# A change to a kernel

A Trainium2 kernel in raw Bass. Each change is traced through the code before it is run; then its result is given, and at the end why.

## The inputs

From the reference program:

~~~python
D_MODEL = 1024
BATCH = 1
SEQ = 1024
DEPTH = 2
N_A_LAYERS = DEPTH // 2
N_B_LAYERS = DEPTH - N_A_LAYERS
CHUNK = 128
GMLP_WIDTH = 2 * D_MODEL
GMLP_GROUPS = 8
N_HEADS = 16
HEAD_DIM = D_MODEL // N_HEADS
D_FF = 4 * D_MODEL
Q_BLOCK = 128
MOD_INIT = 0.5
EPS = 1e-6
kernel_name = "yoco_gmlp_stickbreaking_hybrid"
_drawn_inputs = setup_inputs
def setup_inputs(seed: int = 0) -> dict:
    key = jax.random.key(seed)
    ks = jax.random.split(key, 20)
    D = D_MODEL
    W = GMLP_WIDTH
    def nrm(k, shape, s):
        return jax.random.normal(k, shape, jnp.float32) * s
    return {
        "x": nrm(ks[0], (BATCH, SEQ, D), 1.0),
        "c": nrm(ks[1], (BATCH, D), 1.0),
        "mod_w": nrm(ks[2], (DEPTH, D, 6 * D), MOD_INIT * D ** -0.5),
        "mod_b": nrm(ks[3], (DEPTH, 6 * D), 0.02),
        "norm_g": 1.0 + nrm(ks[4], (DEPTH, 2, D), 0.02),
        "mlp_w_up": nrm(ks[5], (DEPTH, D, D_FF), D ** -0.5),
        "mlp_w_down": nrm(ks[6], (DEPTH, D_FF, D), D_FF ** -0.5),
        "a_w_in": nrm(ks[7], (N_A_LAYERS, D, 2 * W), D ** -0.5),
        "a_v_norm_g": 1.0 + nrm(ks[8], (N_A_LAYERS, W), 0.02),
        "a_w_spatial": nrm(ks[9], (N_A_LAYERS, GMLP_GROUPS, CHUNK, CHUNK), CHUNK ** -0.5),
        "a_b_spatial": 1.0 + nrm(ks[10], (N_A_LAYERS, GMLP_GROUPS, CHUNK), 0.02),
        "a_w_out": nrm(ks[11], (N_A_LAYERS, W, D), W ** -0.5),
        "kv_mod_w": nrm(ks[12], (D, 2 * D), MOD_INIT * D ** -0.5),
        "kv_mod_b": nrm(ks[13], (2 * D,), 0.02),
        "kv_norm_g": 1.0 + nrm(ks[14], (D,), 0.02),
        "kv_w": nrm(ks[15], (D, 2 * D), D ** -0.5),
        "k_norm_g": 1.0 + nrm(ks[16], (HEAD_DIM,), 0.02),
        "b_w_q": nrm(ks[17], (N_B_LAYERS, D, D), D ** -0.5),
        "q_norm_g": 1.0 + nrm(ks[18], (N_B_LAYERS, HEAD_DIM), 0.02),
        "b_w_out": nrm(ks[19], (N_B_LAYERS, D, D), D ** -0.5),
    }
def setup_inputs(seed=0):
    import zlib
    import numpy as np
    out = dict(_drawn_inputs(seed))
    spreads = {}
    factors = {'norm_g': 2.775,
     'a_v_norm_g': 8.0,
     'a_b_spatial': 7.583,
     'kv_mod_b': 6.496,
     'kv_norm_g': 8.0,
     'k_norm_g': 8.0,
     'q_norm_g': 8.0}
    for name, (base, spread) in spreads.items():
        noise = np.random.default_rng([zlib.crc32(name.encode()), seed]).standard_normal(out[name].shape)
        drawn = base * np.exp(spread * noise) if base else spread * noise
        out[name] = __import__('jax').numpy.asarray(drawn.astype(out[name].dtype))
    for name, factor in factors.items():
        out[name] = (out[name] * factor).astype(out[name].dtype)
    return out
~~~

## The kernel

This version passes the check below. Parts that the changes do not touch are left out, as marked.

~~~python
import numpy as np
from contextlib import ExitStack
import concourse.bass as bass
from concourse import mybir
F32 = mybir.dt.float32
F32R = mybir.dt.float32r
ACT = mybir.ActivationFunctionType
ALU = mybir.AluOpType
AX = mybir.AxisListType
P = 128
D = 1024
S = 1024
KT = D // P
HALF = S // 2
W = 2 * D
# ... lines 16 to 18 left out
FF = 4 * D
# ... lines 20 to 24 left out
UPS = FF // P
PAIRS = UPS // 2 - 2
# ... lines 27 to 32 stand in the diff
T_M0 = T_G + W // P
T_KV_V = T_M0 + 2 * (FF // P)
# ... lines 35 to 40 left out
MODS = 14 * KT
MOD_FIRST = 2 * KT
MROWS = P // 4
NORMS = ((SH1A, SC1A), (SH2A, SC2A), (SHKV, SCKV), (SH1B, SC1B), (SH2B, SC2B))
# ... lines 45 to 49 left out
U_K = U_KV_V + 4 * NCHUNK
# ... lines 51 to 70 left out
        u0, j = (U_M1, t - T_M1) if t >= T_M1 else (U_M0, t - T_M0)
# ... lines 72 to 79 left out
    u0 = U_K + KT * stage
# ... lines 81 to 83 left out
def freed(u):
    return u - (U_U - 3)
# ... lines 86 to 104 left out
PIECES = [(k, part, min((KT - b) * P - part * HALF, HALF)) for k, b in enumerate(STRIPS)
# ... lines 106 to 114 left out
class Count:
    def __init__(self, c, s=0, i=None):
        self.c, self.s, self.i = c, (s if i is not None else 0), i
    def __add__(self, n):
        return Count(self.c + n, self.s, self.i)
    def __sub__(self, n):
        return self + (-n)
    def __mul__(self, n):
        return Count(self.c * n, self.s * n, self.i)
    def __floordiv__(self, n):
        assert self.s % n == 0
        return Count(self.c // n, self.s // n, self.i)
    def __mod__(self, n):
        assert self.s % n == 0
        return self.c % n
    @property
    def v(self):
        if self.i is None or self.s == 0:
            return self.c
        return self.i * self.s + self.c
# ... lines 135 to 138 left out
def count_of(m, p, per, n):
    return (p + PAIRS * m) * per + n
def build(nc, xT, cT, wt, modw, crow, modb, ng, vg, qkg, spw, spb, out):
    with ExitStack() as ctx:
        sem_names = """
# ... lines 144 to 146 left out
            sel_ok cc_ok vss_zero m0_rows m0_kept m0_cols crow_ok mod_red mod_vec av_done sq_done s_added col_full
            rs_sqrt rs_rec diag_ok rs_full rs_kept t_done h_hi h_lo v_gelu v_sq v_ss v_gain v_rms v_rstd ws_mask
# ... lines 149 to 155 stand in the diff
        def at(name, shape, dt, off):
            return nc.alloc_sbuf_tensor_at(name, shape, dt, offset=base + off)
        KB = 1024
        RX, RB, RH, RR, RW, RC = 0, 32 * KB, 96 * KB, 160 * KB, 192 * KB, 200 * KB
# ... lines 160 to 162 left out
        W_HI = at("W_HI", [P, 8, RING * P], F32R, RR)
        W_LO = at("W_LO", [P, 8, RING * P], F32R, RR + 16 * KB)
# ... lines 165 to 176 left out
        MODV = small("MODV", MODS)
# ... lines 178 to 184 left out
        EPSC = small("EPSC", 1)
# ... lines 186 to 194 left out
        TN = at("TN", [P, KT, S], F32, RH + 32 * KB)
        SCR = at("SCR", [P, KT, S], F32, RH)
# ... lines 197 to 203 left out
        V = at("V", [P, NCHUNK, W], F32, RB)
        UZ_HI = [at(f"UZ_HI{e}", [P, 4, S], F32R, RH + 32 * KB * e) for e in range(2)]
# ... lines 206 to 216 stand in the diff
        WY_LO = at("WY_LO", [P, 4, P], F32R, RX + 26 * KB)
        HRAW = [at("HRAW0", [P, 4, S], F32, RH), at("HRAW1", [P, 4, S], F32, RH + 16 * KB)]
        HRAWX = at("HRAWX", [P, 4, S], F32, RX + 16 * KB)
# ... lines 220 to 232 left out
        KOUT = [at("KOUTA", [P, 2, S], F32R, RB + 48 * KB), at("KOUTB", [P, 2, S], F32R, RB + 24 * KB)]
# ... lines 234 to 237 left out
        RQ = at("RQ", [P, KT * 2 * KT], F32, RC + 64)
# ... lines 239 to 251 left out
        COLS = PS[:, 5, 0:KT]
# ... lines 253 to 255 left out
        def acc(slot):
            return PS[:, 2 * slot:2 * slot + 2, :]
# ... lines 258 to 262 left out
        HIDD = nc.dram_tensor("hid_scratch", [UPS, P, S], F32).ap()
# ... lines 264 to 274 left out
        def load_raw(sp, n):
            if n.i is not None or n.c >= 4:
                sp.wait_ge(sem["w_lo"], tiles_cut(n - 2).v)
            if n.i is None and 2 <= n.c < 4:
                sp.dma_start(RAW0[:, n % 2, :], wt[n.c]).then_inc(sem[f"raw_in{n.c}"], 16)
            else:
                sp.dma_start(RAW[:, n % 2, :], wt[n.v]).then_inc(sem[f"raw_in{n % 2}"], 16)
        def load_mod(sp, j):
            if j.i is not None or j.c >= 1:
                sp.wait_ge(sem["mod_red"], j.v)
            else:
                sp.wait_ge(sem["crow_ok"], 1)
            sp.dma_start(MODRAW[:], modw[(j + MOD_FIRST).v]).then_inc(sem["mod_in"], 16)
# ... lines 288 to 292 left out
                act.wait_ge(sem["acc_full"], read_before(n).v)
            act.activation(ring_view(W_HI, n), raw_view(n), ACT.Copy).then_inc(sem["w_hi"], 1)
        def cut_lo(dve, n):
            dve.wait_ge(sem["w_hi"], tiles_cut(n).v)
            dve.tensor_tensor(ring_view(W_LO, n), raw_view(n), ring_view(W_HI, n).bitcast(F32),
                              ALU.subtract).then_inc(sem["w_lo"], 1)
        def mod_reduce(dve, j):
            dve.wait_ge(sem["mod_in"], ((j + 1) * 16).v)
            m = j + MOD_FIRST
            dve.scalar_tensor_tensor(MODRAW[:], MODRAW[:], 1.0, flat(CROW), ALU.mult, ALU.mult,
                                     accum_out=MODA[:, bass.ds(m.v, 1)]).then_inc(sem["mod_red"], 1)
        def half_of(k):
            return slice(k * HALF, (k + 1) * HALF)
        def block_pair(x, b, kh):
# ... lines 307 to 309 left out
            hi, lo = (W_HI, W_LO) if x else (WX_HI, WX_LO)
            return hi[:, k, b * P:(b + 1) * P], lo[:, k, b * P:(b + 1) * P]
        BLOCK_AT = {A1: (0, 0), S2: (1, 0), S1: (1, 1), S3: (2, 0), S4: (2, 1), A22: (3, 0)}
        def block_of(x, b):
            if b == A1:
                hi, lo = (W_HI, W_LO) if x else (WX_HI, WX_LO)
                return hi[:, :, 0:P], lo[:, :, 0:P]
            return block_pair(x, *BLOCK_AT[b])
        def raw_block(f, kh):
            return RAW[:, f, :].rearrange("p (k c) -> p k c", k=8)[:, 4 * kh:4 * kh + 4, :]
        def h_block(kh, half):
            k = slice(4 * kh, 4 * kh + 4)
            return H_HI[:, k, half_of(half)], H_LO[:, k, half_of(half)]
# ... lines 323 to 334 stand in the diff
            return ap.rearrange("p k c -> p (k c)")
        block = ctx.enter_context(nc.Block())
        @block.sync
        def _(sp):
# ... lines 339 to 397 left out
            def mlp(m, mods):
                r, s, t0, u0 = MLPS[m]
                sp.wait_ge(sem["acc_free"], freed(u0 - 1))
                sp.dma_start(XD[:], X[:]).then_inc(sem["x_spilled"], 16)
                load_raw(sp, Count(t0 + 5))
                for i in range(4):
# ... lines 404 to 411 stand in the diff
                        sp.wait_ge(sem["h_made"], count_of(m, p, 4, order + 1).v)
                    sp.dma_start(HIDD[tile, :, half_of(half)], HS[p % 2][:, c, :]
                                 ).then_inc(sem[f"hs_out{p % 2}"], 16)
                def load_pair(p):
# ... lines 416 to 461 stand in the diff
                        sp.wait_ge(sem["hid_lo"], (g * 4 + UPS * m + 4).v)
                        load_hid(g + 2, e)
# ... lines 464 to 474 left out
            sp.wait_ge(sem["acc_free"], freed(U_KV_V - 1))
            sp.dma_start(XD[:], X[:]).then_inc(sem["x_spilled"], 16)
# ... lines 477 to 480 left out
                sp.wait_ge(sem["acc_free"], freed(U_KV_V + u))
# ... lines 482 to 496 left out
                    sp.wait_ge(sem["acc_free"], freed(U_K + c))
# ... lines 498 to 514 left out
                    sp.wait_ge(sem["x_spilled"], 32)
# ... lines 516 to 521 left out
                    sp.wait_ge(sem["acc_full"], U_O)
# ... lines 523 to 555 left out
                sp.wait_ge(sem["acc_free"], freed(U_M1 + 60 + k))
# ... lines 557 to 559 left out
        def _(pool):
# ... lines 561 to 571 left out
            pool.memset(VSS[:], 0.0).then_inc(sem["vss_zero"], 1)
# ... lines 573 to 622 stand in the diff
            pool.memset(BLK[0:HD, 0:1], 1.0).then_inc(sem["consts"], 1)
# ... lines 624 to 629 left out
            pool.wait_ge(sem["acc_full"], U_O)
# ... lines 631 to 633 left out
            def head(h, b, before):
                for k in range(KT):
# ... lines 636 to 640 left out
                    pool.tensor_tensor(A[b][:, STRIP[t]:STRIP[t] + w], KEEP[k % 4][:, 0:w], KEEP[k % 4][:, 1:w + 1],
                                       ALU.subtract).then_inc(sem["a_ok"], 1)
            for b in range(4):
                head(Count(b), b, None)
# ... lines 645 to 651 stand in the diff
            act.wait_ge(sem["consts"], 2)
            def square(s, q, u, src, direct):
                if u is not None:
                    act.wait_ge(sem["acc_free"], freed(u))
                if direct is not None:
                    act.activation(direct, src, ACT.Square).then_inc(sem["sq_done"], 1)
# ... lines 658 to 667 left out
            def rms_root(s, half):
                act.wait_ge(sem["col_full"], 2 * s + half + 1)
                act.activation(RSC[:, 4 * half:4 * half + 4], COLS[:, 4 * half:4 * half + 4], ACT.Sqrt,
                               bias=EPSC[:, 0:1], scale=1.0 / D).then_inc(sem["rs_sqrt"], 1)
            def hi_piece(r, i):
                half, k = piece_at(r, i)
                sh = NORMS[r][0] + k
                act.wait_ge(sem["t_done"], 16 * r + i + 1)
                act.activation(H_HI[:, k, half_of(half)], TN[:, k, half_of(half)], ACT.Identity,
                               bias=MODV[:, sh:sh + 1]).then_inc(sem["h_hi"], 1)
# ... lines 678 to 705 left out
                act.wait_ge(sem["acc_full"], (u + U_V + 1).v)
# ... lines 707 to 765 left out
                act.wait_ge(sem["acc_full"], (u + 1).v)
# ... lines 767 to 788 left out
                act.wait_ge(sem["acc_full"], u + 1)
# ... lines 790 to 810 left out
            act.wait_ge(sem["acc_full"], gate_unit(3, 0))
            last_narrow(1, 1, gate_unit(3, 0), T_M0)
# ... lines 813 to 819 stand in the diff
                        f = int(b == A22)
# ... lines 821 to 827 stand in the diff
                    act.wait_ge(sem["product"], count_of(m, p, PRODUCTS, 1).v)
                    act.activation(HS[x][:, 0, :], PS[:, PRODUCT_BANK[0], :], ACT.Copy).then_inc(sem["s_kept"], 1)
# ... lines 830 to 880 stand in the diff
                with act.Fori(0, PAIRS // 2 - 2) as i:
# ... lines 882 to 891 left out
                                act.wait_ge(sem["acc_full"], (g * KT + u0 + 4).v)
# ... lines 893 to 896 left out
                        act.wait_ge(sem["acc_full"], u0 + 4 + 6 * KT)
# ... lines 898 to 913 left out
                act.wait_ge(sem["acc_full"], U_K + c + 1)
# ... lines 915 to 990 left out
            act.wait_ge(sem["acc_full"], U_O)
# ... lines 992 to 1028 left out
        def _(dve):
            dve.sem_inc(sem["acc_free"], 2)
# ... lines 1031 to 1052 left out
                                         ).then_inc(sem["t_done"], 1)
            def lo_piece(r, i):
# ... lines 1055 to 1060 stand in the diff
            def pieces(r, first, stop):
                scale_piece(r, first)
# ... lines 1063 to 1170 left out
                dve.tensor_tensor(z, acc(u % 2)[:, 0, 0:2 * P], z, ALU.mult).then_inc(sem["acc_free"], 1)
# ... lines 1172 to 1199 left out
                dve.wait_ge(sem["acc_full"], (u + 1).v)
                dve.wait_ge(sem["acc_free"], freed(u - 1).v)
                dve.scalar_tensor_tensor(X[:, k, :], flat(acc(u % 2)), MODV[:, gate + k:gate + k + 1], X[:, k, :],
                                         ALU.mult, ALU.add).then_inc(sem["acc_free"], 1)
            def add_x_pair(u, k, gate, half):
                dve.wait_ge(sem["acc_full"], u + 1)
                dve.wait_ge(sem["acc_free"], freed(u - 1))
# ... lines 1207 to 1210 left out
                y.then_inc(sem["acc_free"], 1)
# ... lines 1212 to 1215 left out
                                  ALU.subtract).then_inc(sem["acc_free"], 1)
# ... lines 1217 to 1263 left out
            cut_lo(dve, Count(T_G + 15))
            last_narrow(1, 1, gate_unit(3, 0), G1A, T_M0, T_M0 - 4,
# ... lines 1266 to 1296 stand in the diff
                def combine(p, x, n, after, bank, a, c):
                    dve.wait_ge(sem["product"], count_of(m, p, PRODUCTS, after).v)
                    if n == 1:
                        dve.wait_ge(sem["s_kept"], count_of(m, p, 1, 1).v)
# ... lines 1301 to 1354 stand in the diff
                        mod_reduce(dve, p // 2 * 3 + 49)
                    block_cut(p + 1, 1 - x, S4)
                    block_cut(p + 1, 1 - x, A22)
                    c12(p, x)
                    c21(p, x)
# ... lines 1360 to 1378 stand in the diff
                        pair(Count(2 + x, 2, i), x)
# ... lines 1380 to 1406 stand in the diff
                    for j in range(4):
                        down(Count(7), 1, False, j, False)
# ... lines 1409 to 1414 left out
                dve.wait_ge(sem["acc_full"], U_KV_V + u + 1)
                if u >= 2:
                    dve.wait_ge(sem[f"vs_out{u % 2}"], 16 * (u // 2))
                dve.tensor_copy(VST[:, u % 2, :, :], src).then_inc(sem["acc_free"], 1)
# ... lines 1419 to 1438 left out
                dve.wait_ge(sem["acc_full"], U_K + c + 1)
                dve.wait_ge(sem["kq_sq"], c + 1)
                dve.tensor_copy(KRAW[:, c % 2, :], flat(acc((U_K + c) % 2))).then_inc(sem["acc_free"], 1)
# ... lines 1442 to 1469 left out
                                         ).then_inc(sem["acc_free"], 1)
# ... lines 1471 to 1481 left out
                    dve.wait_ge(sem["acc_full"], U_K + 6)
                    dve.wait_ge(sem["rs_kept"], 2)
                if c == KT:
                    dve.wait_ge(sem["acc_full"], U_K + KT)
# ... lines 1486 to 1565 left out
        def _(pe):
# ... lines 1567 to 1587 left out
                pe.wait_ge(sem["acc_free"], freed(u - 2).v)
# ... lines 1589 to 1595 left out
                mm.then_inc(sem["acc_full"], 1)
# ... lines 1597 to 1600 left out
                    pe.wait_ge(sem["acc_free"], freed(u + i - 2).v)
# ... lines 1602 to 1608 left out
                            pe.wait_ge(sem["h_lo"], piece + 8 * half + k + 1)
# ... lines 1610 to 1612 left out
                            mm.then_inc(sem["acc_full"], 1)
                        if x % 4 == 3:
                            at_quarter(i, x // 4)
            def narrow_halved(n, u, m_hi, m_lo, ready, s):
                for i in range(8):
# ... lines 1618 to 1621 left out
                    pe.wait_ge(sem["acc_free"], freed(u + i - 2).v)
# ... lines 1623 to 1629 left out
                        if (i, m) == (5, 0):
                            spread(s, 0)
# ... lines 1632 to 1642 stand in the diff
                        for k in range(4):
                            if ready is not None and m == 0 and half == 0:
                                ready(k)
                            mm = three(PS[:, 2 * slot + half, :], W_HI[:, 2 * k + m, s * P:(s + 1) * P],
                                       W_LO[:, 2 * k + m, s * P:(s + 1) * P], m_hi[:, k, sl], m_lo[:, k, sl],
                                       k == 0, k == 3)
                    mm.then_inc(sem["acc_full"], 1)
            def token_unit(n, chunk, slot, piece=None):
                s, sl, dst = n % RING, slice(chunk * CHUNK, (chunk + 1) * CHUNK), PS[:, 2 * slot, 0:2 * P]
                for k in range(8):
                    if piece is not None:
                        pe.wait_ge(sem["h_lo"], piece + 8 * (chunk // 4) + k + 1)
                    hi, lo = W_HI[:, k, s * P:(s + 2) * P], W_LO[:, k, s * P:(s + 2) * P]
# ... lines 1656 to 1658 left out
                mm.then_inc(sem["acc_full"], 1)
# ... lines 1660 to 1688 left out
                pe.wait_ge(sem["h_lo"], FIRST_PIECES.index((0, k)) + 1)
# ... lines 1690 to 1696 left out
                        mm.then_inc(sem["acc_full"], 1)
# ... lines 1698 to 1704 left out
                    pe.wait_ge(sem["h_lo"], 16)
# ... lines 1706 to 1739 left out
                    pe.wait_ge(sem["acc_free"], freed(U_U + u - 2))
# ... lines 1741 to 1749 left out
                        pe.wait_ge(sem["acc_free"], freed(u - 2).v)
# ... lines 1751 to 1753 left out
                pe.wait_ge(sem["acc_free"], freed(u - 2))
# ... lines 1755 to 1758 left out
                mm.then_inc(sem["acc_full"], 1)
            pe.wait_ge(sem["acc_free"], freed(U_G - 1))
# ... lines 1761 to 1767 left out
                                 (lambda k: pe.wait_ge(sem["acc_free"], freed(turn_unit(q, k)))) if j == 0 else None)
                    uz_turn(q + 1, j)
            narrow_halved(Count(T_G + 12), Count(gate_unit(3, 0)), UZ_HI[1], UZ_LO[1],
                          lambda k: pe.wait_ge(sem["acc_free"], freed(turn_unit(3, k))), 1)
# ... lines 1772 to 1778 left out
            def mlp(m):
                r, s, t0, u0 = MLPS[m]
                quad(Count(t0), Count(u0), H_HI, H_LO, 16 * r, second_half(s))
                def product(n, w, h):
# ... lines 1783 to 1785 left out
                    mm.then_inc(sem["product"], 1)
                def pair(p, x, first):
                    block = lambda b: block_pair(x, *BLOCK_AT[b])
                    def block_in(b):
                        pe.wait_ge(sem["w_lo"], blocks_cut(m, p, b).v)
                    def made(n):
                        if not first:
                            pe.wait_ge(sem["c_made"], count_of(m, p, PRODUCTS, n).v)
                    def t_in(t):
                        if first:
                            pe.wait_ge(sem["t_lo"], 4 * m + t)
                    block_in(A1)
                    if first:
                        pe.wait_ge(sem["acc_free"], freed(u0 + 2))
                    else:
                        pe.wait_ge(sem["s_kept"], count_of(m, p, 1, 0).v)
                    product(0, block_pair(x, 0, 0), h_block(0, 0))
# ... lines 1803 to 1814 stand in the diff
                    product(4, block(S3), t_block(3))
                    block_in(S4)
                    product(5, block(S4), h_block(1, 1))
                    block_in(A22)
                    t_in(4)
                    pe.wait_ge(sem["c_made"], count_of(m, p, PRODUCTS, 1).v)
                    product(6, block(A22), t_block(4))
# ... lines 1822 to 1826 left out
                def down(g, e, j, first):
# ... lines 1828 to 1836 stand in the diff
                    down(Count(1), 1, j, False)
# ... lines 1838 to 1848 left out
                          lambda k: pe.wait_ge(sem["hid_lo"], UPS - 4 + k + 1), 2)
            for u, (pair, chunk) in enumerate(TOKEN_UNITS):
                pe.wait_ge(sem["w_lo"], tiles_cut(Count(T_KV_V + 2 * pair + 1)).v)
                pe.wait_ge(sem["acc_free"], freed(U_KV_V + u - 2))
# ... lines 1853 to 1951 left out
            pe.wait_ge(sem["acc_free"], freed(U_O - 1))
# ... lines 1953 to 2019 left out
~~~

## The check

Each version is built for the chip and then run in the instruction-level simulator with its race detector on. The run must end, and the outputs must be finite and agree with the reference within bounds. A version can fail by a data race, a semaphore race, a deadlock, NaN or inf, wrong values, a read of memory that it has not written, or a refusal by the build. The simulator fills memory that was never written with NaN and refuses most reads of bytes that still belong to an earlier tile.

## Change 1, to the kernel above

~~~diff
--- before.py
+++ after.py
@@ -27,6 +27,7 @@
 PRODUCTS = 7
 BLOCKS = 6
 A1, S2, S1, S3, S4, A22 = range(BLOCKS)
+RELU_AT = {2: 1, 5: 2, 6: 3, 7: 4}
 T_V = 0
 T_U = T_V + W // P
 T_G = T_U + W // P
@@ -149,7 +150,7 @@
             ws_hi ws_lo sp_hi sp_lo sp_full acc_full acc_free u_gelu uz_hi hid_hi hid_lo kq_sq kq_full
             kq_sqrt kq_inv kq_rec kq_bc kq_norm kq_hi kq_lo ident_ok mask_ok z_full keep_ok scanned
             a_ok at_full at_kept o_hi o_lo x_back_hi sp_z sp_zd
-            t_sum t_hi t_lo p_kept t4_part t4_sum w_sum product s_kept c_made h_made hs_out0 hs_out1 hr_in0 hr_in1 xm_lo xm_hi
+            t_sum t_hi t_lo r_made relu_made pl_out0 pl_out1 w_sum product s_kept c_made h_made hs_out0 hs_out1 hr_in0 hr_in1 xm_lo xm_hi
         """.split()
         sem = {n: ctx.enter_context(nc.semaphore(n)) for n in sem_names}
         base = -(-nc.sbuf_base // 32) * 32
@@ -206,11 +207,11 @@
         UZ_LO = [at(f"UZ_LO{e}", [P, 4, S], F32R, RH + 32 * KB * e + 16 * KB) for e in range(2)]
         HID_HI = [at(f"HID_HI{e}", [P, 4, S], F32R, RB + 32 * KB * e) for e in range(2)]
         HID_LO = [at(f"HID_LO{e}", [P, 4, S], F32R, RB + 32 * KB * e + 16 * KB) for e in range(2)]
-        T_HI = [at(f"T_HI{n}", [P, 4, HALF], F32R, RB + 16 * KB * n) for n in range(3)]
-        T_LO = [at(f"T_LO{n}", [P, 4, HALF], F32R, RB + 16 * KB * n + 8 * KB) for n in range(3)]
-        T_RAW = [at(f"T_RAW{n}", [P, 4, HALF], F32, RB + 16 * KB * n + 8 * KB) for n in range(3)]
+        T_HI = [at(f"T_HI{n}", [P, 4, HALF], F32R, RB + 16 * KB * n) for n in range(4)]
+        T_LO = [at(f"T_LO{n}", [P, 4, HALF], F32R, RB + 16 * KB * n + 8 * KB) for n in range(4)]
+        T_RAW = [at(f"T_RAW{n}", [P, 4, HALF], F32, RB + 16 * KB * n + 8 * KB) for n in range(4)]
         S_RAW = [at("S_RAW0", [P, 8, 3 * P], F32, RX + 12 * KB), at("S_RAW1", [P, 8, RING * P], F32, RR + 16 * KB)]
-        HS = [at("HS0", [P, 4, HALF], F32, RB + 56 * KB), at("HS1", [P, 4, HALF], F32, RB + 48 * KB)]
+        HP = [at(f"HP{n}", [P, 2, HALF], F32, off) for n, off in enumerate((RB + 32 * KB, RB + 36 * KB, RX + 28 * KB))]
         WX_HI = at("WX_HI", [P, 8, 3 * P], F32R, RX)
         WX_LO = at("WX_LO", [P, 8, 3 * P], F32R, RX + 12 * KB)
         WY_HI = at("WY_HI", [P, 4, P], F32R, RX + 24 * KB)
@@ -323,12 +324,15 @@
         def h_exact(kh, half):
             return tuple(h.bitcast(F32) for h in h_block(kh, half))
         def t_block(t):
-            return (T_HI[t - 1][:], T_LO[t - 1][:]) if t < 4 else h_block(0, 1)
+            return T_HI[t - 1][:], T_LO[t - 1][:]
         def sum_block(x, b):
             s, kh = BLOCK_AT[b]
             return S_RAW[x][:, 4 * kh:4 * kh + 4, s * P:(s + 1) * P]
         def t_raw(t):
-            return T_RAW[t - 1][:] if t < 4 else TN[:, 0:4, half_of(1)]
+            return T_RAW[t - 1][:]
+        def plain_out(i):
+            return HP[i][:] if i < 3 else HS[1][:, 2:4, :]
+        HS = [SCR[:, 0:4, half_of(1)], TN[:, 0:4, half_of(1)]]
         PRODUCT_BANK = [0, 1, 2, 3, 4, 5, 2]
         MLPS = ((1, 1, T_M0, U_M0), (4, 3, T_M1, U_M1))
         def whole(ap):
@@ -404,8 +408,8 @@
                     half, a = divmod(i, 2)
                     sp.wait_ge(sem["acc_free"], freed(u0 + i))
                     for b in range(2):
-                        sp.dma_start(HIDD[2 * a + b, :, half_of(half)], HS[i // 2][:, 2 * (i % 2) + b, :]
-                                     ).then_inc(sem[f"hs_out{i // 2}"], 16)
+                        sp.dma_start(HIDD[2 * a + b, :, half_of(half)], plain_out(i)[:, b, :]
+                                     ).then_inc(sem[f"pl_out{i // 2}"], 16)
                 def store(p, order, f, c, half):
                     tile = (p * 2 + 4 + f).v
                     if order is not None:
@@ -416,46 +420,48 @@
                     sp.wait_ge(sem["w_lo"], blocks_cut(m, p, A22).v)
                     for f in range(2):
                         sp.dma_start(RAW[:, f, :], wt[(p * 2 + t0 + 6 + f).v]).then_inc(sem[f"raw_in{f}"], 16)
-                def two_pairs(i, stop=2):
-                    for x in range(stop):
-                        p = Count(x, 2, i) if i is not None else Count(2 * (PAIRS // 2 - 1) + x)
-                        load_pair(p)
-                        store(p, 0, 0, 0, 0)
-                        if mods:
-                            load_mod(sp, p // 2 * 3 + 49 + 2 * x)
-                        if mods and x == 0:
-                            load_mod(sp, p // 2 * 3 + 50)
-                        store(p, 2, 0, 1, 1)
-                        store(p, 3, 1, 2, 0)
-                        store(p, None, 1, 3, 1)
+                def pair(p, x):
+                    store(p, 0, 0, 0, 0)
+                    load_pair(p + 1)
+                    if mods:
+                        load_mod(sp, p // 2 * 3 + 49 + 2 * x)
+                    store(p, 2, 0, 1, 1)
+                    if mods and x == 0:
+                        load_mod(sp, p // 2 * 3 + 50)
+                    store(p, 3, 1, 2, 0)
+                    store(p, None, 1, 3, 1)
+                load_pair(Count(0))
                 with sp.Fori(0, PAIRS // 2 - 1) as i:
-                    two_pairs(i)
-                two_pairs(None, 1)
+                    for x in range(2):
+                        pair(Count(x, 2, i), x)
+                pair(Count(PAIRS - 2), 0)
                 p = Count(PAIRS - 1)
-                load_pair(p)
+                def load_hid(g, e):
+                    sp.dma_start(HRAW[e][:], HIDD[bass.ds((g * 4).v, 4)].rearrange("j p s -> p j s")
+                                 ).then_inc(sem[f"hr_in{e}"], 16)
                 sp.wait_ge(sem["product"], count_of(m, p, PRODUCTS, 1).v)
                 for b in range(2):
-                    sp.wait_ge(sem[f"hs_out{b}"], 16 * UPS * m + 64)
+                    sp.wait_ge(sem[f"pl_out{b}"], 64 * (m + 1))
                 sp.dma_start(HRAWX[:], HIDD[0:4].rearrange("j p s -> p j s")).then_inc(sem["hr_in0"], 16)
+                store(p, 0, 0, 0, 0)
+                load_raw(sp, Count(t0 + UPS + 2))
+                sp.wait_ge(sem["hr_in0"], 64 * m + 16)
                 sp.dma_start(X[:, 0:4, :], XD[:, 0:4, :]).then_inc(sem["xm_lo"], 16)
-                store(p, 0, 0, 0, 0)
+                load_raw(sp, Count(t0 + UPS + 3))
                 if mods:
                     load_mod(sp, Count(69))
-                load_raw(sp, Count(t0 + UPS + 2))
+                sp.wait_ge(sem["product"], count_of(m, p, PRODUCTS, 6).v)
+                for b in range(2):
+                    sp.wait_ge(sem[f"hs_out{b}"], 64 * (PAIRS // 2) * m + 64)
+                load_hid(Count(1), 1)
+                store(p, 2, 0, 1, 1)
                 sp.wait_ge(sem["hid_lo"], UPS * m + 4)
                 sp.dma_start(X[:, 4:8, :], XD[:, 4:8, :]).then_inc(sem["xm_hi"], 16)
-                store(p, 2, 0, 1, 1)
-                load_raw(sp, Count(t0 + UPS + 3))
                 store(p, 3, 1, 2, 0)
                 store(p, None, 1, 3, 1)
                 load_raw(sp, Count(t0 + UPS + 4))
-                sp.wait_ge(sem["product"], count_of(m, p, PRODUCTS, PRODUCTS).v)
                 for b in range(2):
-                    sp.wait_ge(sem[f"hs_out{b}"], 16 * UPS * (m + 1))
-                def load_hid(g, e):
-                    sp.dma_start(HRAW[e][:], HIDD[bass.ds((g * 4).v, 4)].rearrange("j p s -> p j s")
-                                 ).then_inc(sem[f"hr_in{e}"], 16)
-                load_hid(Count(1), 1)
+                    sp.wait_ge(sem[f"hs_out{b}"], 64 * (PAIRS // 2) * (m + 1))
                 with sp.Fori(0, 3) as i:
                     for e in range(2):
                         g = Count(e, 2, i)
@@ -573,50 +579,6 @@
             pool.wait_ge(sem["spw_in"], 16)
             pool.affine_select(out=WS_RAW[:], in_=WS_RAW[:], compare_op=ALU.is_ge, fill=0.0, base=0,
                                pattern=[[0, GROUPS], [-1, CHUNK]], channel_multiplier=1).then_inc(sem["ws_mask"], 1)
-            def mlp(m):
-                r, s, t0, u0 = MLPS[m]
-                def t_sum(t, a, b, op):
-                    out = t_raw(t)
-                    pool.tensor_tensor(out, a, b, op
-                                       ).then_inc(sem["t_sum"], 1)
-                def weight_sums(p, x):
-                    n = p * 2 + t0 + 4
-                    for f in range(2):
-                        pool.wait_ge(sem[f"raw_in{f}"], (n // 2 * 16).v)
-                    done = count_of(m, p, 4, 0)
-                    lo = {b: sum_block(x, b) for b in (S1, S2, S3, S4)}
-                    pool.tensor_tensor(lo[S1], raw_block(1, 0), raw_block(1, 1), ALU.add).then_inc(sem["w_sum"], 1)
-                    pool.wait_ge(sem["w_sum"], (done + 1).v)
-                    pool.tensor_tensor(lo[S2], lo[S1], raw_block(0, 0), ALU.subtract).then_inc(sem["w_sum"], 1)
-                    pool.wait_ge(sem["w_sum"], (done + 2).v)
-                    pool.tensor_tensor(lo[S4], raw_block(0, 1), lo[S2], ALU.subtract).then_inc(sem["w_sum"], 1)
-                    pool.tensor_tensor(lo[S3], raw_block(0, 0), raw_block(1, 0), ALU.subtract).then_inc(sem["w_sum"], 1)
-                pool.wait_ge(sem["acc_full"], u0)
-                pool.wait_ge(sem["h_lo"], 16 * r + 12)
-                t_sum(1, *h_exact(0, 0), ALU.add)
-                t_sum(3, *h_exact(0, 1), ALU.add)
-                pool.wait_ge(sem["t_sum"], 6 * m + 2)
-                t_sum(1, t_raw(3), t_raw(1), ALU.subtract)
-                pool.wait_ge(sem["h_lo"], 16 * r + 16)
-                t_sum(2, *h_exact(1, 1), ALU.add)
-                pool.wait_ge(sem["t_sum"], 6 * m + 4)
-                t_sum(3, t_raw(2), t_raw(3), ALU.subtract)
-                pool.wait_ge(sem["t_sum"], 6 * m + 5)
-                t_sum(2, t_raw(2), t_raw(1), ALU.subtract)
-                pool.wait_ge(sem["x_spilled"], 16 + 32 * m)
-                weight_sums(Count(0), 0)
-                pool.wait_ge(sem["acc_full"], u0 + 4)
-                pool.wait_ge(sem["t_lo"], 4 * m + 2)
-                pool.tensor_tensor(t_raw(4), h_exact(1, 0)[0], T_HI[1][:].bitcast(F32),
-                                   ALU.subtract).then_inc(sem["t4_part"], 1)
-                def next_sums(p):
-                    pool.wait_ge(sem["product"], count_of(m, p, PRODUCTS, 1).v)
-                    weight_sums(p + 1, (p + 1) % 2)
-                with pool.Fori(0, PAIRS // 2 - 1) as i:
-                    for x in range(2):
-                        next_sums(Count(x, 2, i))
-                next_sums(Count(PAIRS - 2))
-            mlp(0)
             pool.wait_ge(sem["acc_free"], freed(U_KV_V - 1))
             pool.memset(BLK[:], 0.0).then_inc(sem["consts"], 1)
             pool.wait_ge(sem["consts"], 3)
@@ -645,7 +607,6 @@
             with pool.Fori(0, HEADS // 4 - 1) as i:
                 for b in range(4):
                     head(Count(4 + b, 4, i), b, Count(1 + b // 2, 2, i))
-            mlp(1)
         @block.scalar
         def _(act):
             act.sem_inc(sem["v_gelu"], 2)
@@ -813,7 +774,7 @@
             def mlp(m):
                 r, s, t0, u0 = MLPS[m]
                 def t_cut(t, sums):
-                    act.wait_ge(*sums)
+                    act.wait_ge(sem["t_sum"], 6 * m + sums)
                     act.activation(t_block(t)[0], t_raw(t), ACT.Copy).then_inc(sem["t_hi"], 1)
                 def block_cut(p, x, b):
                     if b in (A1, A22):
@@ -821,7 +782,7 @@
                         act.wait_ge(sem[f"raw_in{f}"], ((p * 2 + t0 + 4) // 2 * 16).v)
                         src = raw_block(1, 1) if f else RAW[:, 0, :].rearrange("p (k c) -> p k c", k=8)
                     else:
-                        act.wait_ge(sem["w_sum"], count_of(m, p, 4, {S1: 1, S2: 2, S4: 3, S3: 4}[b]).v)
+                        act.wait_ge(sem["w_sum"], count_of(m, p, 4, {S1: 1, S3: 2, S2: 3, S4: 4}[b]).v)
                         src = sum_block(x, b)
                     act.activation(block_of(x, b)[0], src, ACT.Copy).then_inc(sem["w_hi"], 1)
                 def keep(p, x):
@@ -830,51 +791,72 @@
                 def hid_hi(g, j, e, src):
                     act.wait_ge(sem[f"hr_in{e}"], (g // 2 * 16 + 16 * 4 * m + 16).v)
                     act.activation(HID_HI[e][:, j, :], src[:, j, :], ACT.Copy).then_inc(sem["hid_hi"], 1)
+                def finish(p, x, n, c):
+                    h = HS[x][:, c, :]
+                    act.wait_ge(sem["c_made"], count_of(m, p, PRODUCTS, n).v)
+                    act.activation(h, h, ACT.Relu).then_inc(sem["relu_made"], 1)
+                    act.wait_ge(sem["relu_made"], (count_of(m, p, 4, RELU_AT[n]) + 4 * (m + 1)).v)
+                    act.activation(h, h, ACT.Square).then_inc(sem["h_made"], 1)
                 def pair(p, x, first, last):
                     if not first:
-                        act.wait_ge(sem[f"hs_out{x}"], (p // 2 * 64 + 16 * UPS * m + 64).v)
-                    else:
-                        act.wait_ge(sem[f"hs_out{x}"], 16 * UPS * m + 64)
+                        act.wait_ge(sem[f"hs_out{x}"], (p // 2 * 64 + 64 * (PAIRS // 2) * m).v)
+                    elif x:
+                        act.wait_ge(sem["pl_out1"], 64 * (m + 1))
                     keep(p, x)
                     if last:
-                        act.wait_ge(sem["product"], count_of(m, p, PRODUCTS, 2).v)
-                        down_cut(UPS)
-                        act.wait_ge(sem["product"], count_of(m, p, PRODUCTS, 4).v)
-                        down_cut(UPS + 1)
-                        for j in range(4):
-                            hid_hi(Count(0), j, 0, HRAWX)
+                        for n in range(2):
+                            act.wait_ge(sem["product"], count_of(m, p, PRODUCTS, 2 * n + 2).v)
+                            down_cut(UPS + n)
+                        finish(p, x, 2, 0)
+                        hid_hi(Count(0), 0, 0, HRAWX)
+                        hid_hi(Count(0), 1, 0, HRAWX)
+                        finish(p, x, 5, 3)
+                        hid_hi(Count(0), 2, 0, HRAWX)
+                        hid_hi(Count(0), 3, 0, HRAWX)
                         act.wait_ge(sem["product"], count_of(m, p, PRODUCTS, 6).v)
                         down_cut(UPS + 2)
-                        act.wait_ge(sem["product"], count_of(m, p, PRODUCTS, 7).v)
+                        finish(p, x, 6, 1)
+                        finish(p, x, 7, 2)
                         return
-                    block_cut(p + 1, 1 - x, A1)
-                    block_cut(p + 1, 1 - x, S2)
-                    block_cut(p + 1, 1 - x, S1)
-                    if first and x == 0:
-                        t_cut(4, (sem["t4_sum"], m + 1))
-                    block_cut(p + 1, 1 - x, S3)
-                    block_cut(p + 1, 1 - x, S4)
-                    block_cut(p + 1, 1 - x, A22)
+                    for b in range(BLOCKS):
+                        block_cut(p + 1, 1 - x, b)
+                    finish(p, x, 2, 0)
+                    finish(p, x, 5, 3)
+                    finish(p, x, 6, 1)
+                    finish(p, x, 7, 2)
                 def down_cut(j):
                     n = Count(t0 + j)
                     act.wait_ge(sem[f"raw_in{n % 2}"], (n // 2 * 16).v)
                     act.activation(ring_view(W_HI, n), raw_view(n), ACT.Copy).then_inc(sem["w_hi"], 1)
                 def plain(i):
+                    h = plain_out(i)
                     act.wait_ge(sem["acc_full"], u0 + i + 1)
-                    act.activation(HS[i // 2][:, 2 * (i % 2):2 * (i % 2) + 2, :], acc((u0 + i) % 2), ACT.Copy
-                                   ).then_inc(sem["p_kept"], 1)
+                    act.wait_ge(sem["acc_free"], freed(u0 + i - 1))
+                    act.activation(h, acc((u0 + i) % 2), ACT.Relu).then_inc(sem["relu_made"], 1)
+                    act.wait_ge(sem["relu_made"], count_of(m, Count(0), 4, 0).v + 4 * m + i + 1)
+                    act.activation(h, h, ACT.Square).then_inc(sem["acc_free"], 1)
                 rms_root(s, 1)
                 plain(0)
                 for i in range(8, 16):
+                    k = i - 8
                     hi_piece(r, i)
+                    sh = NORMS[r][0] + k
+                    act.activation(t_raw(3 if k < 4 else 2)[:, k % 4, :], TN[:, k, half_of(1)], ACT.Identity,
+                                   bias=MODV[:, sh:sh + 1]).then_inc(sem["r_made"], 1)
                 plain(1)
-                t_cut(1, (sem["t_sum"], 6 * m + 3))
-                t_cut(2, (sem["t_sum"], 6 * m + 6))
-                t_cut(3, (sem["t_sum"], 6 * m + 6))
                 act.wait_ge(sem["x_spilled"], 16 + 32 * m)
+                block_cut(Count(0), 0, A1)
+                t_cut(2, 4)
+                t_cut(1, 2)
+                block_cut(Count(0), 0, S2)
+                block_cut(Count(0), 0, S1)
                 plain(2)
-                for b in range(BLOCKS):
-                    block_cut(Count(0), 0, b)
+                act.wait_ge(sem["pl_out0"], 64 * (m + 1))
+                t_cut(3, 3)
+                block_cut(Count(0), 0, S3)
+                block_cut(Count(0), 0, S4)
+                block_cut(Count(0), 0, A22)
+                t_cut(4, 6)
                 plain(3)
                 pair(Count(0), 0, True, False)
                 pair(Count(1), 1, True, False)
@@ -1055,6 +1037,8 @@
                 half, k = piece_at(r, i)
                 sh = NORMS[r][0] + k
                 dve.wait_ge(sem["h_hi"], 16 * r + i + 1)
+                if r in (1, 4) and i >= 8:
+                    dve.wait_ge(sem["r_made"], 8 * (r // 4) + i - 7)
                 dve.scalar_tensor_tensor(H_LO[:, k, half_of(half)], TN[:, k, half_of(half)], MODV[:, sh:sh + 1],
                                          H_HI[:, k, half_of(half)].bitcast(F32), ALU.add, ALU.subtract
                                          ).then_inc(sem["h_lo"], 1)
@@ -1266,31 +1250,27 @@
                         lambda: mod_vectors(MOD_FIRST + 8, MOD_FIRST + 48, (1, 2), MOD_FIRST + T_M0))
             def mlp(m, gate, mods):
                 r, s, t0, u0 = MLPS[m]
-                def plain(i):
-                    h = HS[i // 2][:, 2 * (i % 2):2 * (i % 2) + 2, :]
-                    dve.wait_ge(sem["p_kept"], 4 * m + i + 1)
-                    dve.scalar_tensor_tensor(h, h, 0.0, h, ALU.max, ALU.mult).then_inc(sem["acc_free"], 1)
-                def t_cut(t):
+                def t_sum(t, a, b, op, known):
+                    dve.wait_ge(sem["t_sum"], 6 * m + known)
+                    dve.tensor_tensor(t_raw(t), a, b, op).then_inc(sem["t_sum"], 1)
+                def t_cut(t, n):
                     hi, lo = t_block(t)
-                    dve.wait_ge(sem["t_hi"], 4 * m + t)
-                    if t < 3:
-                        dve.wait_ge(sem["t_sum"], 6 * m + 6)
+                    dve.wait_ge(sem["t_hi"], 4 * m + n)
                     dve.tensor_tensor(lo, t_raw(t), hi.bitcast(F32), ALU.subtract).then_inc(sem["t_lo"], 1)
-                def t4_sum():
-                    part = SCR[:, 0:4, half_of(1)]
-                    dve.wait_ge(sem["acc_full"], u0 + 4)
-                    dve.wait_ge(sem["t_lo"], 4 * m + 2)
-                    dve.tensor_tensor(part, h_exact(1, 0)[1], T_LO[1][:].bitcast(F32), ALU.subtract
-                                      ).then_inc(sem["t4_part"], 1)
-                    dve.wait_ge(sem["t4_part"], 2 * m + 2)
-                    dve.tensor_tensor(t_raw(4), t_raw(4), part, ALU.add).then_inc(sem["t4_sum"], 1)
+                def weight_sums(p, x):
+                    done = count_of(m, p, 4, 0)
+                    to = {b: sum_block(x, b) for b in (S1, S2, S3, S4)}
+                    for f in range(2):
+                        dve.wait_ge(sem[f"raw_in{f}"], ((p * 2 + t0 + 4) // 2 * 16).v)
+                    dve.tensor_tensor(to[S1], raw_block(1, 0), raw_block(1, 1), ALU.add).then_inc(sem["w_sum"], 1)
+                    dve.tensor_tensor(to[S3], raw_block(0, 0), raw_block(1, 0), ALU.subtract).then_inc(sem["w_sum"], 1)
+                    dve.wait_ge(sem["w_sum"], (done + 1).v)
+                    dve.tensor_tensor(to[S2], to[S1], raw_block(0, 0), ALU.subtract).then_inc(sem["w_sum"], 1)
+                    dve.wait_ge(sem["w_sum"], (done + 3).v)
+                    dve.tensor_tensor(to[S4], raw_block(0, 1), to[S2], ALU.subtract).then_inc(sem["w_sum"], 1)
                 def block_cut(p, x, b):
                     hi, lo = block_of(x, b)
                     dve.wait_ge(sem["w_hi"], blocks_cut(m, p, b).v)
-                    if b == S1:
-                        dve.wait_ge(sem["w_sum"], count_of(m, p, 4, 2).v)
-                    if b == S2:
-                        dve.wait_ge(sem["w_sum"], count_of(m, p, 4, 3).v)
                     src = (RAW[:, 0, :].rearrange("p (k c) -> p k c", k=8) if b == A1 else
                            raw_block(1, 1) if b == A22 else sum_block(x, b))
                     dve.tensor_tensor(lo, src, hi.bitcast(F32), ALU.subtract).then_inc(sem["w_lo"], 1)
@@ -1301,54 +1281,42 @@
                     else:
                         dve.wait_ge(sem["c_made"], count_of(m, p, PRODUCTS, n - 1).v)
                     dve.tensor_tensor(HS[x][:, c, :], PS[:, bank, :], HS[x][:, a, :], ALU.add).then_inc(sem["c_made"], 1)
-                def finish(p, x, n, c):
-                    h = HS[x][:, c, :]
-                    dve.wait_ge(sem["c_made"], count_of(m, p, PRODUCTS, n).v)
-                    dve.scalar_tensor_tensor(h, h, 0.0, h, ALU.max, ALU.mult).then_inc(sem["h_made"], 1)
                 def c11(p, x):
                     combine(p, x, 1, 3, PRODUCT_BANK[2], 0, 1)
                     combine(p, x, 2, 3, PRODUCT_BANK[1], 0, 0)
-                    finish(p, x, 2, 0)
                 def c22(p, x):
                     combine(p, x, 3, 5, PRODUCT_BANK[4], 1, 2)
                     combine(p, x, 4, 5, PRODUCT_BANK[3], 1, 1)
                     combine(p, x, 5, 5, PRODUCT_BANK[3], 2, 3)
-                    finish(p, x, 5, 3)
                 def c12(p, x):
                     combine(p, x, 6, 6, PRODUCT_BANK[5], 1, 1)
-                    finish(p, x, 6, 1)
                 def c21(p, x):
                     combine(p, x, 7, 7, PRODUCT_BANK[6], 2, 2)
-                    finish(p, x, 7, 2)
                 def hid_lo(g, j, e, src):
                     dve.wait_ge(sem["hid_hi"], (g * 4 + UPS * m + j + 1).v)
                     dve.tensor_tensor(HID_LO[e][:, j, :], src[:, j, :], HID_HI[e][:, j, :].bitcast(F32), ALU.subtract
                                       ).then_inc(sem["hid_lo"], 1)
-                def pair(p, x, first=False, last=False):
-                    if first:
-                        t4_sum()
+                def pair(p, x, last=False):
                     if last:
+                        for n in range(2):
+                            cut_lo(dve, Count(t0 + UPS + n))
                         c11(p, x)
                         if mods:
                             mod_reduce(dve, p // 2 * 3 + 50)
-                        cut_lo(dve, Count(t0 + UPS))
-                        hid_lo(Count(0), 0, 0, HRAWX)
-                        cut_lo(dve, Count(t0 + UPS + 1))
                         c22(p, x)
-                        for j in range(1, 4):
+                        for j in range(4):
                             hid_lo(Count(0), j, 0, HRAWX)
                         c12(p, x)
                         cut_lo(dve, Count(t0 + UPS + 2))
                         c21(p, x)
                         return
                     block_cut(p + 1, 1 - x, A1)
+                    weight_sums(p + 1, 1 - x)
                     c11(p, x)
                     if mods:
                         mod_reduce(dve, p // 2 * 3 + 48 + 2 * x)
                     block_cut(p + 1, 1 - x, S2)
                     block_cut(p + 1, 1 - x, S1)
-                    if first:
-                        t_cut(4)
                     block_cut(p + 1, 1 - x, S3)
                     c22(p, x)
                     if mods and x == 0:
@@ -1360,19 +1328,29 @@
                 for q in range(5 if s < 3 else 6, 8):
                     add_squares(s, q, total(s, 1))
                 inverse(s, 1)
-                plain(0)
+                dve.wait_ge(sem["acc_full"], u0)
+                t_sum(1, *h_exact(0, 0), ALU.add, 0)
                 dve.wait_ge(sem["rs_full"], 2 * s + 2)
                 pieces(r, 8, 12)
                 pieces(r, 12, 16)
-                plain(1)
-                t_cut(1)
-                t_cut(2)
-                t_cut(3)
-                plain(2)
-                for b in range(BLOCKS):
-                    block_cut(Count(0), 0, b)
-                plain(3)
-                pair(Count(0), 0, first=True)
+                t_sum(1, t_raw(3), t_raw(1), ALU.subtract, 1)
+                t_sum(3, t_raw(2), t_raw(3), ALU.subtract, 2)
+                t_sum(2, t_raw(2), t_raw(1), ALU.subtract, 3)
+                t_sum(4, *h_exact(1, 0), ALU.add, 4)
+                dve.wait_ge(sem["x_spilled"], 16 + 32 * m)
+                block_cut(Count(0), 0, A1)
+                weight_sums(Count(0), 0)
+                t_sum(4, t_raw(4), t_raw(2), ALU.subtract, 5)
+                t_cut(2, 1)
+                t_cut(1, 2)
+                block_cut(Count(0), 0, S2)
+                block_cut(Count(0), 0, S1)
+                t_cut(3, 3)
+                block_cut(Count(0), 0, S3)
+                block_cut(Count(0), 0, S4)
+                block_cut(Count(0), 0, A22)
+                t_cut(4, 4)
+                pair(Count(0), 0)
                 pair(Count(1), 1)
                 with dve.Fori(0, PAIRS // 2 - 2) as i:
                     for x in range(2):
@@ -1380,27 +1358,29 @@
                 pair(Count(PAIRS - 2), 0)
                 pair(Count(PAIRS - 1), 1, last=True)
                 dve.wait_ge(sem["xm_lo"], 16 * m + 16)
-                def down(g, e, following, j, ld):
+                def down(g, e, following, j, ld, late=False):
                     n = g * 4 + t0 + UPS + j
                     if n.i is not None or n.c + AHEAD < TILES:
                         if (n + AHEAD).c < t0 + 64 or n.i is not None:
                             cut_lo(dve, n + AHEAD)
-                    if following:
-                        if j == 0:
-                            for b in range(2):
-                                dve.wait_ge(sem[f"hs_out{b}"], 16 * UPS * m + 16 * UPS)
+                    if following and not late:
                         hid_lo(g + 1, j, 1 - e, HRAW[1 - e])
-                    if ld:
-                        mod_reduce(dve, g * 4 + 69 + j)
                     for b in range(2):
                         k = 2 * j + b
                         if k == 4:
                             dve.wait_ge(sem["xm_hi"], 16 * m + 16)
                         add_x(g * KT + u0 + 4 + k, k, gate)
-                with dve.Fori(0, 3) as i:
+                        if ld and b == 0:
+                            mod_reduce(dve, g * 4 + 69 + j)
+                    if following and late:
+                        hid_lo(g + 1, j, 1 - e, HRAW[1 - e])
+                for g in range(2):
+                    for j in range(4):
+                        down(Count(g), g, True, j, mods, g == 0)
+                with dve.Fori(0, 2) as i:
                     for e in range(2):
                         for j in range(4):
-                            down(Count(e, 2, i), e, True, j, mods)
+                            down(Count(2 + e, 2, i), e, True, j, mods)
                 for j in range(4):
                     down(Count(6), 0, True, j, mods and j < 3)
                 if m == 1:
@@ -1632,11 +1612,13 @@
                     mm.then_inc(sem["acc_full"], 1)
                     if i == 4:
                         column_sums(s, 0)
-            def narrow_units(n, u, m_hi, m_lo, ready=None):
+            def narrow_units(n, u, m_hi, m_lo, ready=None, second=None):
                 s = n % RING
                 pe.wait_ge(sem["w_lo"], tiles_cut(n).v)
                 for m in range(2):
                     slot = (u + m) % 2
+                    if m == 1 and second is not None:
+                        second()
                     pe.wait_ge(sem["acc_free"], freed(u + m - 2).v)
                     for half in range(2):
                         sl = slice(half * HALF, (half + 1) * HALF)
@@ -1803,12 +1785,13 @@
                     made(-5)
                     product(1, block_pair(x, 0, 1), h_block(1, 0))
                     block_in(S2)
-                    t_in(2)
+                    t_in(1)
                     if first:
                         pe.wait_ge(sem["acc_free"], freed(u0 + 3))
                     made(0)
                     product(2, block(S2), t_block(2))
                     block_in(S1)
+                    t_in(2)
                     product(3, block(S1), t_block(1))
                     block_in(S3)
                     t_in(3)
@@ -1828,9 +1811,8 @@
                     n, u = g * 4 + t0 + UPS + j, g * KT + u0 + 4 + 2 * j
                     if j == 0:
                         ready = lambda k: pe.wait_ge(sem["hid_lo"], (g * 4 + UPS * m + k + 1).v)
-                    if first:
-                        pe.wait_ge(sem["c_made"], PRODUCTS * PAIRS * (m + 1))
-                    narrow_units(n, u, HID_HI[e], HID_LO[e], ready if j == 0 else None)
+                    second = (lambda: pe.wait_ge(sem["c_made"], PRODUCTS * PAIRS * (m + 1))) if first else None
+                    narrow_units(n, u, HID_HI[e], HID_LO[e], ready if j == 0 else None, second)
                 for j in range(4):
                     down(Count(0), 0, j, j == 0)
                 for j in range(4):
~~~

### Trace

1. Hunks in order.
- `RELU_AT` is added. Semaphores `t4_part`, `t4_sum`, `p_kept` go; `r_made`, `relu_made`, `pl_out0/1` come.
- SBUF: a fourth `T_*` block at RB+48..64 KB; `HS` moves to `SCR`/`TN` [0:4, half 1]; `HP` sits at RB+32, RB+36 and RX+28 KB.
- Sync: plain stores use `pl_out`; `two_pairs` becomes `pair`, with `load_pair(p + 1)` placed earlier; the tail loads are reordered.
- Pool: its whole `mlp` goes, so token and weight sums move to Vector.
- Scalar: `finish` and `plain` do Relu then Square; `r_made` copies are added; cuts are reordered.
- Vector: `t_sum`, `weight_sums` and `t_cut` are added or reordered; `finish` goes; `down` and `add_x` are reordered.
- PE: `t_in` order changes, and `second` delays the `c_made` wait.

2. New SBUF places. `HP[n]` is 2*512*4 = 4 KB. HP0 and HP1 cover RB+32..40 KB, which is `T_HI[2]` (block T3). Could T3 overwrite plain output still being stored? Scalar runs `act.wait_ge(sem["pl_out0"], 64 * (m + 1))` before `t_cut(3, 3)`, and units 0 and 1 make 4 DMAs of 16 = 64. Closed. HP2 covers RX+28..32 KB, above `WY_LO`, which ends at 26+2 = 28 KB; `plain(2)` follows the `x_spilled` wait. Closed.

3. Token sums. Vector's order is t1, t1, t3, t2, t4, t4, so counts 2, 3, 4 and 6 finish T1, T3, T2 and T4. Scalar's `t_cut(2, 4)`, `t_cut(1, 2)`, `t_cut(3, 3)` and `t_cut(4, 6)` match. Vector's `t_hi` counts 1, 2, 3, 4 follow the same order. Are `t_raw(3)` and `t_raw(2)` written before Vector uses them? `lo_piece` waits `r_made` at `8 * (r // 4) + i - 7`: 1..8 for r=1, 9..16 for r=4. All eight copies are therefore seen before the second sum.

4. Relu counts. Plain waits 60m+i+1; a pair waits 4(p+14m)+n+4(m+1). For m=0, plain uses 1..4 and pair 0 uses 5..8. For m=1, plain begins at 61, after 56+4. `h_made` orders 1, 3, 4 are c=0, 1, 2, which agrees with `store`. Nothing is lost here.

5. Weight sums. Vector makes S1, S3, S2, S4; Scalar's map `{S1: 1, S3: 2, S2: 3, S4: 4}` agrees. S4 waits for done+3, which covers S2. Scalar's S2 cut waits for 3, and Vector runs `weight_sums` right after `block_cut(p + 1, 1 - x, A1)`, before anything needing later Scalar work. No cycle there.

6. Sync pair 0, m=0. `load_pair(p)` waits `blocks_cut(m, p, A22)` and fetches `wt[p * 2 + t0 + 6 + f]`, the tiles of pair p+1. The prologue `load_pair(Count(0))` fetches pair 1. In the loop, `store(p, 0, 0, 0, 0)` needs h_made 1, so Scalar must first cut all six blocks of pair 1; their RAW is already loaded. That wait can be met.

7. Next on Sync is `load_pair(p + 1)`, i.e. `load_pair(1)`. It waits until Vector has cut A22 of pair 1. The helper's body is left out, but its use on `w_hi` and `w_lo` in `block_cut` and `block_in` fixes it as a count through the named block, and A22 is the last of six. That cut belongs to Vector's `pair(Count(0), 0)`, which cuts the blocks of p+1 = 1.

8. Vector's order in that pair: A1, `weight_sums`, `c11`, `mod_reduce` 48, S2, S1, S3, `c22`, then for `mods and x == 0` `mod_reduce(dve, p // 2 * 3 + 49)`, then S4 and A22. With p=0 the second reduction is j=49, which waits `mod_in` >= 50*16 = 800.

9. Who supplies increment 50 of `mod_in`? Sync's `load_mod(sp, p // 2 * 3 + 49 + 2 * x)`, which for p=0 is 49, now sits after `load_pair(p + 1)`. Could it have been issued earlier? `load_mod` waits `mod_red` >= 49, so reduction 48 must be done; that one is inside Vector's pair 0 after `c11`. Sync's earlier lines cannot have passed that wait: pair 0's Vector work needs `load_pair(0)` for pair 1's RAW, which Sync issues just before the loop. `MODRAW` is also one buffer.

10. The cycle: Sync at `load_pair(1)` waits for w_lo of A22, pair 1. Vector waits at `mod_reduce(49)` for mod_in 800, ahead of A22. The only DMA giving it is queued on Sync behind the blocked wait. In the previous order, `load_mod` 49 and 50 both came before `load_pair(1)`, so Vector could pass. Does another engine increment either semaphore? `w_lo` for these blocks comes from Vector's `block_cut`, and `mod_in` from `load_mod`; the printed lines show no other source. The Trainium skill's hang page names an unsatisfiable set of semaphore waits as a usual kernel-level cause.

11. Does `mods` hold at m=0? The call lines are left out. The preceding `mod_vectors(MOD_FIRST + 8, MOD_FIRST + 48, ...)` stops at 48 of the 112-16 = 96 columns, and the mlp's indices run on from 48 through 69, so the first mlp must carry them.

12. Remaining places. The early `load_hid(Count(1), 1)` writes RH+16..32 KB after product 6, and waits 64 on each `hs_out`, covering pairs 0 and 1 (tiles 4..7). PE's `second` keeps the `c_made` wait before unit 1. No earlier certain fault appears.

13. The counts and overlaps traced in steps 2 to 5 close. The loop of waits in step 10 does not depend on timing and is met in the first pair of the first mlp, so the run is forecast to stop with Sync, then Vector, Scalar and PE, waiting for ever.

Verdict before the run: it deadlocks (chance of passing: 4 in 100).

### Result

The version deadlocked.

~~~text
DeadlockException: Deadlock detected!
simulate(): machine quiescent with 51 timeline(s) still parked — deadlock:
  core 0 I-11504: parked on SemWait { wait: SyncWait { sync_type: semaphore, id: 202, ant_name: Some("c_made"), wait_mode: sem_ge_imm, wait_value: Some(7), wait_reg: None }, receive_overhead_ns: 29 }
  core 0 I-11522: 
~~~

## Trying a fix

Step 10 found it. The printed `c_made` 7 is pair 0's last combination, which Vector reaches only after `mod_reduce` 49 and A22; the message is cut before its other waits. `load_mod` 49 must precede `load_pair(p + 1)`; `load_mod` 50 is first needed one pair later.

~~~diff
--- before.py
+++ after.py
@@ -423,7 +423,7 @@
                 def pair(p, x):
                     store(p, 0, 0, 0, 0)
-                    load_pair(p + 1)
                     if mods:
                         load_mod(sp, p // 2 * 3 + 49 + 2 * x)
+                    load_pair(p + 1)
                     store(p, 2, 0, 1, 1)
                     if mods and x == 0:
~~~

`load_mod` 49 waits only for reduction 48, which follows `c11` and uses RAW already loaded, so Vector then passes reduction 49 and cuts A22. With x = 1, load 51 waits for reduction 50, whose load went out in pair 0. Counts and the order of `mod_in` stay as they were. The remaining risk is a race or stall that the deadlock hid, in the moved HS and T buffers or in the left-out down-projection loads. Chance of passing: 80 in 100.

The patched version passed the check.

The run confirms that issuing `load_mod` first breaks the cycle and that no fault hidden behind it fails the check; it did not run on a chip. One phrase of the try is wrong: reduction 48 reads `MODRAW` and `CROW`, not RAW. The RAW tiles already loaded serve the A1 cut and `weight_sums`, which stand ahead of it on Vector. The patch cures the fault and keeps `load_pair(p + 1)` before the later stores. The added wait on `mod_red` costs that prefetch no order, since the reduction already precedes A22 on Vector. Moving reduction 49 behind A22 would likely serve too, untested.

## Why change 1 failed

A queue stops at an unmet wait, so a load placed behind one cannot supply what the wait's own producer needs first. The rule comes from the code.

Before the change `mod_reduce` 49 also stood ahead of A22, but `load_mod` 49 and 50 both preceded the `load_pair` of pair 1. A chip would hang too (not run).

The trace in hindsight. The forecast was right. Step 10 decided it, resting on the order read out in steps 7 to 9. One detail is false: step 11 ends the mlp's indices at 69, while `mod_reduce(dve, g * 4 + 69 + j)` carries them to 6 * 4 + 69 + 2 = 95, the last of the 96 columns. Its conclusion about `mods` stands.

Recounted: 50 * 16 = 800 for `mod_in`, 61 for the first plain `relu_made` wait of the second mlp, and 5..8 for pair 0 all hold.

Step 7 rested on the left-out body of `blocks_cut`, and step 11 on the left-out `mlp` call lines. The deadlock and the pass of the patched version support both readings: exchanging these two Sync loads matters only if `mods` holds and the wait is met by a cut behind the reduction.

To carry over. When a prefetch on an in-order queue moves ahead of another load, check whether the wait it carries is met only after a consumer that itself waits for that other load, and trace the first trip across both queues.
